# A change to a kernel

A Trainium2 kernel in raw Bass. Each change is traced through the code before it is run; then its result is given, and at the end why.

## The inputs

From the reference program:

~~~python
D_MODEL = 1024
BATCH = 1
SEQ = 1024
DEPTH = 1
DEC_BATCH = 1
DEC_SEQ = 64
PAST_LEN = 1024
CHUNK = 64
Q_BLOCK = 128
MIX_WIDTH = D_MODEL // 2
H_A = 4
DV_A = MIX_WIDTH // H_A
DK_A = DV_A // 2
QK_A = H_A * DK_A
GATE_RANK = 16
GATE_TAU = 16.0
H_B = 8
DH_B = MIX_WIDTH // H_B
N_BRANCH = 2
N_GROUPS = 4
EXPERTS_PER_GROUP = 8
N_EXPERTS = N_GROUPS * EXPERTS_PER_GROUP
TOP_K = 2
D_EXPERT = D_MODEL // 2
MOE_BLOCK = 128
RMS_EPS = 1e-6
SPLIT_POINTS = (QK_A, 2 * QK_A, 2 * QK_A + MIX_WIDTH, 2 * QK_A + 2 * MIX_WIDTH,
                2 * QK_A + 2 * MIX_WIDTH + GATE_RANK, 2 * QK_A + 3 * MIX_WIDTH + GATE_RANK,
                2 * QK_A + 4 * MIX_WIDTH + GATE_RANK, 2 * QK_A + 5 * MIX_WIDTH + GATE_RANK)
IN_WIDTH = 2 * QK_A + 5 * MIX_WIDTH + GATE_RANK + N_BRANCH * D_MODEL
kernel_name = 'gla_stickbreak_hmoe_stream_step'
_drawn_inputs = setup_inputs
def setup_inputs(seed: int = 0) -> dict:
    key = jax.random.key(seed)
    ks = jax.random.split(key, 24)
    f32 = jnp.float32
    def nrm(k, shape, scale):
        return jax.random.normal(k, shape, f32) * scale
    return {
        'x_prompt': nrm(ks[0], (BATCH, SEQ, D_MODEL), 1.0),
        'x_sample': nrm(ks[1], (DEC_BATCH, DEC_SEQ, D_MODEL), 1.0),
        'state_gla': nrm(ks[2], (DEPTH, DEC_BATCH, H_A, DK_A, DV_A), 0.5),
        'cache_sb_k': nrm(ks[3], (DEPTH, DEC_BATCH, PAST_LEN, H_B, DH_B), 1.0),
        'cache_sb_v': nrm(ks[4], (DEPTH, DEC_BATCH, PAST_LEN, H_B, DH_B), 1.0),
        'norm_mix_gain': 1.0 + nrm(ks[5], (DEPTH, D_MODEL), 0.02),
        'w_in': nrm(ks[6], (DEPTH, D_MODEL, IN_WIDTH), D_MODEL ** -0.5),
        'w_gla_gate_up': nrm(ks[7], (DEPTH, GATE_RANK, QK_A), GATE_RANK ** -0.5),
        'b_gla_gate': nrm(ks[8], (DEPTH, QK_A), 0.02),
        'gla_norm_gain': 1.0 + nrm(ks[9], (DEPTH, DV_A), 0.02),
        'w_branch': nrm(ks[10], (DEPTH, N_BRANCH, MIX_WIDTH, D_MODEL), MIX_WIDTH ** -0.5),
        'w_out': nrm(ks[11], (DEPTH, D_MODEL, D_MODEL), D_MODEL ** -0.5),
        'norm_ffn_gain': 1.0 + nrm(ks[12], (DEPTH, D_MODEL), 0.02),
        'w_router_group': nrm(ks[13], (DEPTH, D_MODEL, N_GROUPS), D_MODEL ** -0.5),
        'b_router_group': nrm(ks[14], (DEPTH, N_GROUPS), 0.01),
        'w_router_expert': nrm(ks[15], (DEPTH, D_MODEL, N_EXPERTS), D_MODEL ** -0.5),
        'b_router_expert': nrm(ks[16], (DEPTH, N_EXPERTS), 0.01),
        'w_exp_gate': nrm(ks[17], (DEPTH, N_EXPERTS, D_MODEL, D_EXPERT), D_MODEL ** -0.5),
        'w_exp_up': nrm(ks[18], (DEPTH, N_EXPERTS, D_MODEL, D_EXPERT), D_MODEL ** -0.5),
        'w_exp_down': nrm(ks[19], (DEPTH, N_EXPERTS, D_EXPERT, D_MODEL), D_EXPERT ** -0.5),
        'norm_final_gain': 1.0 + nrm(ks[20], (D_MODEL,), 0.02),
    }
def setup_inputs(seed=0):
    import zlib
    import numpy as np
    out = dict(_drawn_inputs(seed))
    spreads = {}
    factors = {'b_gla_gate': 6.45,
     'b_router_group': 4.42,
     'b_router_expert': 3.395,
     'norm_final_gain': 25.504,
     'gla_norm_gain': 3.158,
     'cache_sb_k': 2.791}
    for name, (base, spread) in spreads.items():
        noise = np.random.default_rng([zlib.crc32(name.encode()), seed]).standard_normal(out[name].shape)
        drawn = base * np.exp(spread * noise) if base else spread * noise
        out[name] = __import__('jax').numpy.asarray(drawn.astype(out[name].dtype))
    for name, factor in factors.items():
        out[name] = (out[name] * factor).astype(out[name].dtype)
    return out
~~~

## The kernel

This version passes the check below. Parts that the changes do not touch are left out, as marked.

~~~python
from contextlib import ExitStack
import numpy as np
import concourse.bass as bass
from concourse import mybir
P = 128
D = 1024
SEQ, DEC, PAST = 1024, 64, 1024
TILES = (SEQ + DEC + P - 1) // P
PROMPT_TILES = SEQ // P
ROWS = TILES * P
SAMPLE = TILES - 1
KD = D // P
MIX = D // 2
H_A, DV = 4, 128
DK = 64
QK = H_A * DK
# ... lines 17 to 20 left out
GROUPS, PER_GROUP, EXPERTS = 4, 8, 32
ROUTES = GROUPS + EXPERTS
FF = D // 2
EPS = 1e-6
N = 512
# ... lines 26 to 53 left out
    def __init__(self, engine, sem, start=0):
        self.engine, self.sem, self.start, self.count = engine, sem, start, 0
# ... lines 56 to 107 left out
def project(nc, s, io):
    RAW, PIECES, STAGES, BANKS = 4, 4, 6, 6
    PER_PIECE = KD // PIECES
    with ExitStack() as ctx:
        sb = lambda name, shape, dt=F32: ctx.enter_context(nc.sbuf_tensor(name, shape, dt))
        sem = semaphores(nc, ctx)
        ht_hi = sb("ht_hi", [P, KD, ROWS], F32R)
        ht_lo = sb("ht_lo", [P, KD, ROWS], F32R)
        w_raw = sb("w_raw", [P, RAW, PER_PIECE, N])
        w_hi = sb("w_hi", [P, 2, KD, N], F32R)
        w_lo = sb("w_lo", [P, 2, KD, N], F32R)
# ... lines 119 to 122 left out
        stat = sb("stat_mix", [P, 2, 3])
        square = w_raw[:, 0].rearrange("p k n -> p (k n)")
# ... lines 125 to 130 left out
        x_zeroed = sem("x_zeroed")
# ... lines 132 to 138 left out
        rooted = sem("rooted_mix")
# ... lines 140 to 142 left out
        w_loaded = [sem(f"w_loaded{j}") for j in range(RAW)]
        w_high = sem("w_high")
        w_split = sem("w_split")
# ... lines 146 to 153 left out
        def high_part(act, t):
            act.wait_ge(turned, t + 1)
            act.activation(ht_hi[:, :, t * P:(t + 1) * P], turned_banks(t), ACT.Copy).then_inc(ht_high, 1)
# ... lines 157 to 273 left out
        def _(pe):
# ... lines 275 to 298 left out
            for b, width in enumerate((N, N, P)):
                cols = slice(b * N, b * N + width)
# ... lines 301 to 306 left out
def stick(nc, s, io):
# ... lines 308 to 310 left out
    NAT_K, NAT_C, NATS = TILES, 2 * TILES, 2 * TILES + PROMPT_TILES
    GROUP_STARTS = list(range(0, NATS, 4))
# ... lines 313 to 342 left out
    with ExitStack() as ctx:
        sb = lambda name, shape, dt=F32: ctx.enter_context(nc.sbuf_tensor(name, shape, dt))
        sem = semaphores(nc, ctx)
# ... lines 346 to 382 left out
        def key_columns(i, a, n):
            first = NAT_C + a if i == SAMPLE and a < SAMPLE else NAT_K + a
# ... lines 385 to 430 left out
        def prep_columns(group):
            first = GROUP_STARTS[group]
            return first, min(4, NATS - first)
        def high_part(act, half, group, turn, turn_count):
            first, n = prep_columns(group)
            act.wait_ge(turned, turn_count)
            act.activation(qk_hi[:, half, first * P:(first + n) * P], t_bank[:, turn % TB, 0:n * P],
                           ACT.Copy).then_inc(high, 1)
        def output(act, body, u):
# ... lines 440 to 468 left out
        def _(dve):
# ... lines 470 to 472 left out
            def low_part(half, group, turn, high_count):
                first, n = prep_columns(group)
                cols = slice(first * P, (first + n) * P)
# ... lines 476 to 481 left out
            with dve.Fori(0, PAIRS // 2) as body:
                for ev in steps:
                    if ev["z"] is not None:
# ... lines 485 to 487 left out
                        at = ROWS - (i + 1) * P + a * P
# ... lines 489 to 508 left out
        def _(pool):
            pool.sem_inc(weighed, BETA)
            with pool.Fori(0, PAIRS // 2) as body:
                for u in range(PER_BODY):
                    _, _, i, a, n = work(u)
                    at = ROWS - (i + 1) * P + a * P
# ... lines 515 to 518 left out
                    pool.tensor_tensor(weight[:, u % W, 0:n * P], beta[:, u % BETA, 0:n * P],
                                       prod[:, unit_of(u) % PROD, at + 1:at + 1 + n * P], ALU.mult).then_inc(weighed, 1)
        @block.tensor
        def _(pe):
            pe.sem_inc(attended, WT)
            def prep(half, group, turn, moved_count):
                first, n = prep_columns(group)
# ... lines 526 to 532 left out
            with pe.Fori(0, PAIRS // 2) as body:
                for ev in steps:
# ... lines 535 to 566 left out
                    if ev["av"] is not None:
# ... lines 568 to 577 left out
                            last = pe.matmul(out, weight_t[:, u % WT, j * P:(j + 1) * P],
                                             nat_v[:, pair, v, head * DH:(head + 1) * DH],
                                             start=(a + n == i + 1 and j == 0), stop=(a == 0 and j == n - 1))
# ... lines 581 to 586 stand in the diff
    with ExitStack() as ctx:
        sb = lambda name, shape, dt=F32: ctx.enter_context(nc.sbuf_tensor(name, shape, dt))
        sem = semaphores(nc, ctx)
# ... lines 590 to 594 left out
        gain = sb("gain_gla", [P, DV])
# ... lines 596 to 608 left out
        square = sb("square_gla", [P, 2, MIX])
        stat = sb("stat_gla", [P, 3, TILES, H_A])
# ... lines 611 to 620 left out
        mixed, squared, summed_sq, rooted = sem("mixed_gla"), sem("squared_gla"), sem("summed_sq"), sem("rooted_gla")
# ... lines 622 to 645 left out
        def squares(act, t):
            act.wait_ge(mixed, t + 1)
            if t >= 2:
                act.wait_ge(summed_sq, t - 1)
            act.activation(square[:, t % 2], bank[:, t % 4], ACT.Square).then_inc(squared, 1)
        def state_step(dve, chain, t):
# ... lines 652 to 666 left out
            dve.tensor_scalar(state[:, j, 1], added[:, 1], ends[:, t, 1, 1:2], None, ALU.mult).then_inc(stated, 1)
        def output(dve, t):
# ... lines 669 to 700 left out
        def _(pe):
# ... lines 702 to 710 left out
            for t in range(TILES):
                spans = s.spans[:, 0:3:2] if t == SAMPLE else s.spans[:, 0:2]
                for g in range(G):
                    at = t * QK + g * P
# ... lines 715 to 740 left out
        def _(act):
# ... lines 742 to 746 left out
            for b, at, width in SPREAD:
                act.wait_ge(clamped, b + 1)
                cols = slice(at, at + width)
                act.activation(grow[:, cols], gate[:, cols], ACT.Exp).then_inc(grown, 1)
                act.activation(shrink[:, cols], gate[:, cols], ACT.Exp, scale=-1.0).then_inc(grown, 1)
# ... lines 752 to 757 left out
            for t in range(TILES):
# ... lines 759 to 762 left out
                for u in range(2):
                    rows = slice(u * DK, (u + 1) * DK)
                    act.activation(turned_q[rows, t, u], blocks[rows, 0:G], ACT.Copy).then_inc(turned_out, 1)
                act.activation(turned_k[:, t], blocks[:, G:2 * G], ACT.Copy).then_inc(turned_out, 1)
# ... lines 767 to 769 left out
        def _(dve):
            dve.wait_ge(small_in, 64)
            dve.wait_ge(gated, 1)
            for b, at, width in SPREAD:
                dve.tensor_tensor(gate[:, at:at + width], bank[:, b, 0:width],
                                  bias[:].rearrange("p a n -> p (a n)")[:, 0:width], ALU.add).then_inc(biased, 1)
            dve.memset(state[:, 0], 0.0).then_inc(state_zero, 1)
            dve.wait_ge(gate_act, 3)
            for b, at, width in SPREAD:
                cols = slice(at, at + width)
                dve.scalar_tensor_tensor(log_a[:, cols], gate[:, cols], 0.0, decay[:, cols], ALU.min,
                                         ALU.subtract).then_inc(log_done, 1)
# ... lines 782 to 787 left out
            for t in range(TILES + 2):
                if t < TILES:
                    cols = slice(t * QK, (t + 1) * QK)
                    dve.wait_ge(qkvr_in, 16 * TILES)
                    dve.wait_ge(grown, 2 * (t * QK // N + 1))
                    dve.scalar_tensor_tensor(q[:, t], q[:, t], DK ** -0.5, grow[:, cols], ALU.mult,
                                             ALU.mult).then_inc(scaled, 1)
                    dve.tensor_tensor(k[:, t], k[:, t], shrink[:, cols], ALU.mult).then_inc(scaled, 1)
                if 1 <= t <= TILES:
                    state_step(dve, chain, t - 1)
                if t >= 2:
# ... lines 799 to 805 left out
                    dve.tensor_tensor(att[:, u], clean[:, u % 2],
                                      s.causal[:].unsqueeze(1).to_broadcast([P, H_A, P]), ALU.mult).then_inc(masked, 1)
                    if u >= 2:
                        output(dve, u - 2)
            output(dve, TILES - 2)
            output(dve, TILES - 1)
        @block.gpsimd
# ... lines 813 to 840 stand in the diff
        m, m_b = sb("m", [P, D]), sb("m_b", [P, D])
        m_hi, m_lo = sb("m_hi", [P, KD, P], F32R), sb("m_lo", [P, KD, P], F32R)
        x_t, x_new, h_new = sb("x_t", [P, D]), sb("x_new", [P, D]), sb("h_new", [P, D])
        h_turned = sb("h_turned", [P, KD, P])
# ... lines 845 to 851 stand in the diff
        both = sb("both", [P, EXPERTS], BF16)
        place, picked = sb("place", [P, EXPERTS]), sb("picked", [P, 2, EXPERTS])
# ... lines 854 to 861 left out
        y = ctx.enter_context(nc.psum_tensor("y_bank", [P, 2, D], F32))
        turn = ctx.enter_context(nc.psum_tensor("turn_bank", [P, KD, P], F32))
# ... lines 864 to 870 stand in the diff
        opened, a_done, b_done, m_chain, m_done = (sem("gates_open"), sem("branch_a"), sem("branch_b"), sem("m_chain"),
                                                   sem("m_done"))
        m_turned, m_high, m_low, out_done = sem("m_turned"), sem("m_high"), sem("m_low"), sem("out_done")
        x_done, squared, meaned, rooted, h_done = (sem("x_done"), sem("squared_ffn"), sem("meaned"), sem("rooted_ffn"),
# ... lines 875 to 883 left out
        def load_tile(sp, t, kind, sample=False):
            if kind == "o":
                sp.dma_start(o_nat[:], io["mixed"][bass.ds(t * P, P), :]).then_inc(o_in, 16)
            elif kind == "gates":
                sp.dma_start(gates[:], io["projected"][bass.ds(t * P, P), COL_GATES:MAIN]).then_inc(gates_in, 16)
            else:
                src = io["x_rows"] if sample else io["x_prompt"]
                sp.dma_start(x_t[:], src[bass.ds(t * P, P), :]).then_inc(x_in, 16)
        def feed(sp, t, gates_next=True, o_after=True, output=True, x_next="prompt"):
# ... lines 893 to 898 left out
            if output:
                sp.wait_ge(x_done, t)
                sp.dma_start(io["x_mid"][bass.ds((t - 1) * P, P), :], x_new[:]).then_inc(x_stored, 16)
# ... lines 902 to 904 left out
                sp.dma_start(io["h_mid"][bass.ds((t - 1) * P, P), :], h_new[:]).then_inc(h_stored, 16)
        @block.sync
        def _(sp):
            load_tile(sp, 0, "o")
            load_tile(sp, 0, "gates")
# ... lines 910 to 918 stand in the diff
                    sp.dma_start(w_route[:], io["w_router"].rearrange("(k p) n -> p k n", p=P)).then_inc(small_in, 16)
            sp.wait_ge(o_turned, 1)
            load_tile(sp, 1, "o")
            feed(sp, 0, output=False)
            with sp.Fori(1, SAMPLE - 1) as t:
                feed(sp, t)
# ... lines 925 to 930 stand in the diff
            for n in range(D // N):
# ... lines 932 to 940 stand in the diff
                last = pe.transpose(turn[:, k], source[:, k * P:(k + 1) * P], s.ident[:])
            return last
# ... lines 943 to 951 stand in the diff
            turned(pe, h_new).then_inc(h_turned_s, 1)
        def route(pe, t):
            pe.wait_ge(h_out, t + 1)
            for k in range(KD):
                last = pe.matmul(route_out, h_turned[:, k], w_route[:, k], start=(k == 0), stop=(k == KD - 1))
# ... lines 957 to 960 left out
            pe.matmul(y[:, 1, EXPERTS:2 * EXPERTS], s.ones_b[:], both[:], start=True, stop=True).then_inc(counted, 1)
        def step_pe(pe, t, branches=True, o_next=True, output=True, routes=True):
# ... lines 963 to 968 stand in the diff
                pe.wait_ge(counts_read, t - 1)
            if branches:
# ... lines 971 to 977 stand in the diff
                pe.wait_ge(o_in, t * 16 + 32)
                turned(pe, o_nat).then_inc(o_turned, 1)
            if output:
                if routes:
                    pe.wait_ge(logits_read, t - 1)
                output_half(pe, 1).then_inc(out_done, 1)
            if branches:
# ... lines 985 to 991 left out
        def _(pe):
            pe.wait_ge(o_in, 16)
            turned(pe, o_nat).then_inc(o_turned, 1)
            pe.wait_ge(w_split, KD)
            step_pe(pe, 0, output=False, routes=False)
            pe.wait_ge(w_split, PIECES)
# ... lines 998 to 1004 left out
        def h_evac(act, t):
            act.wait_ge(h_turned_s, t + 1)
            act.activation(h_turned[:], turn[:], ACT.Copy).then_inc(h_out, 1)
        def step_act(act, t, branches=True, o_next=True, output=True, routes=True):
            if routes:
                h_evac(act, t - 2)
            if o_next:
                act.wait_ge(o_turned, t + 2)
                act.activation(o_hi[:], turn[:], ACT.Copy).then_inc(o_high, 1)
                act.wait_ge(gates_in, t * 16 + 32)
                act.activation(gates[:], gates[:], ACT.Sigmoid).then_inc(opened, 1)
            if branches:
                act.wait_ge(m_turned, t + 1)
                act.activation(m_hi[:], turn[:], ACT.Copy).then_inc(m_high, 1)
            if output:
                act.wait_ge(x_done, t)
                act.wait_ge(meaned, t)
                act.activation(square, x_new[:], ACT.Square, accum_out=stat[:, 0:1]).then_inc(squared, 1)
        @block.scalar
        def _(act):
# ... lines 1025 to 1027 left out
            for j in range(PIECES):
                if j == 1:
                    act.wait_ge(gates_in, 16)
# ... lines 1031 to 1039 stand in the diff
                step_act(act, t)
            step_act(act, SAMPLE, o_next=False)
            step_act(act, SAMPLE + 1, branches=False, o_next=False)
            step_act(act, SAMPLE + 2, branches=False, o_next=False, output=False)
        def first_peak(dve, chain, values, width, top, number, iota):
            chain.link(dve.tensor_reduce(top, values, X, ALU.max))
            chain.link(dve.tensor_scalar(cand[:, 0:width], values, top, 64.0, ALU.is_lt, ALU.mult))
            chain.link(dve.tensor_tensor(cand[:, 0:width], cand[:, 0:width], iota, ALU.add))
            chain.link(dve.tensor_reduce(number, cand[:, 0:width], X, ALU.min))
        def choose(dve, t, base):
# ... lines 1050 to 1069 left out
            dve.tensor_tensor(both[:], s.hot[:, bass.ds(t * 2, 1)].rearrange("p a e -> p (a e)"),
                              s.hot[:, bass.ds(t * 2 + 1, 1)].rearrange("p a e -> p (a e)"), ALU.add).then_inc(hot_done, 1)
            return chain.count
        def assign(dve, t, base):
# ... lines 1074 to 1076 left out
            dve.tensor_tensor(s.carry[:], s.carry[:], y[:, 1, EXPERTS:2 * EXPERTS], ALU.add).then_inc(counts_read, 1)
            chain.link(dve.tensor_tensor(picked[:], s.hot[:, bass.ds(t * 2, 2)],
                                         place[:].unsqueeze(1).to_broadcast([P, 2, EXPERTS]), ALU.mult))
            at = s.at[:, bass.ds(t * 2, 2)]
# ... lines 1081 to 1084 left out
            dve.scalar_tensor_tensor(slot[:, bass.ds(t, 1)].rearrange("p a k -> p (a k)"), slot_f[:, 0],
                                     s.nowhere[:, bass.ds(t, 1)], slot_f[:, 1], ALU.add, ALU.add).then_inc(slots_ready, 1)
            return chain.count
        ROUTE_LINKS, PLACE_LINKS = 21, 5
        def read_logits(dve, t):
            dve.wait_ge(routed, t + 1)
            dve.tensor_tensor(logits[:], route_out, b_route[:], ALU.add).then_inc(logits_read, 1)
        def step_dve(dve, t, branches=True, o_next=True, output=True, routes=True):
            if branches:
# ... lines 1094 to 1097 left out
                dve.wait_ge(b_done, t + 1)
                chain.link(dve.tensor_tensor(m_b[:], y[:, 1], gates[:, D:], ALU.mult))
                dve.tensor_tensor(m[:], m[:], m_b[:], ALU.add).then_inc(m_done, 1)
# ... lines 1101 to 1104 left out
            if o_next:
                dve.wait_ge(o_high, t + 2)
                dve.tensor_tensor(o_lo[:], turn[:], o_hi[:].bitcast(F32), ALU.subtract).then_inc(o_low, 1)
            if output:
# ... lines 1109 to 1111 left out
                dve.tensor_tensor(x_new[:], out[:], x_t[:], ALU.add).then_inc(x_done, 1)
            if branches:
                dve.wait_ge(m_high, t + 1)
                dve.tensor_tensor(m_lo[:], turn[:], m_hi[:].bitcast(F32), ALU.subtract).then_inc(m_low, 1)
            if output:
                dve.wait_ge(squared, t)
                dve.tensor_scalar(stat[:, 1:2], stat[:, 0:1], 1.0 / D, EPS, ALU.mult, ALU.add).then_inc(meaned, 1)
                dve.wait_ge(rooted, t)
                dve.wait_ge(h_stored, t * 16)
                dve.scalar_tensor_tensor(h_new[:], x_new[:], stat[:, 2:3], gain[:], ALU.mult, ALU.mult).then_inc(h_done, 1)
# ... lines 1122 to 1161 left out
        def _(dve):
# ... lines 1163 to 1165 left out
            for j in range(PIECES):
                if j == 1:
# ... lines 1168 to 1175 stand in the diff
            with dve.Fori(2, SAMPLE) as t:
                step_dve(dve, t)
            step_dve(dve, SAMPLE, o_next=False)
            step_dve(dve, SAMPLE + 1, branches=False, o_next=False)
            step_dve(dve, SAMPLE + 2, branches=False, o_next=False, output=False)
            late(dve)
        @block.gpsimd
        def _(pool):
# ... lines 1184 to 1186 left out
            for t in range(TILES + 1):
                if t < TILES:
                    pool.wait_ge(meaned, t + 2)
                    pool.tensor_tensor(stat[:, 2:3], stat[:, 1:2], s.root[:, 0:1], ALU.pow).then_inc(rooted, 1)
# ... lines 1191 to 1202 left out
def experts(nc, s, io):
    G0, U0, G1, U1, D0, D1 = range(6)
    HALF = KD // 2
    FK = FF // P
# ... lines 1207 to 1219 stand in the diff
        gu = ctx.enter_context(nc.psum_tensor("gu_bank", [P, 2, N], F32))
        y = ctx.enter_context(nc.psum_tensor("ye_bank", [P, D], F32))
        turn_x = ctx.enter_context(nc.psum_tensor("turn_x", [P, KD, P], F32))
        turn_a = ctx.enter_context(nc.psum_tensor("turn_a", [P, FK, P], F32))
# ... lines 1224 to 1226 left out
        x_zeroed = sem("x_nat_zeroed")
        loaded = [sem(f"we_loaded{j}") for j in range(6)]
# ... lines 1229 to 1234 left out
        y_moved, y_scattered = sem("y_moved"), sem("y_scattered")
        gather_set, scatter_set = sem("gather_set"), sem("scatter_set")
        gather_begun, scatter_begun = sem("gather_begun"), sem("scatter_begun")
        block = ctx.enter_context(nc.Block())
        def count_of(engine):
# ... lines 1240 to 1257 stand in the diff
                    load_piece(sp, j, b, b)
            end = count_of(sp)
            with sp.Fori(1, end - 2) as i:
                now, later = owner_of(sp, i), owner_of(sp, i + 2)
                for j, b, expert in ((D0, i, now), (G0, i + 2, later), (D1, i, now), (U0, i + 2, later),
                                     (G1, i + 2, later), (U1, i + 2, later)):
                    load_piece(sp, j, b, expert)
            for back in (2, 1):
                expert = owner_of(sp, end - back)
# ... lines 1267 to 1274 left out
        def gate_up(pe, i):
            pe.wait_ge(x_low, i + 1)
            pe.wait_ge(a_done, i)
            for j in (G0, U0, G1, U1):
                pe.wait_ge(split[j], i + 2)
                for kk in range(HALF):
                    k = (j // 2) * HALF + kk
                    cols = slice(kk * FF, (kk + 1) * FF)
# ... lines 1283 to 1287 left out
        def down(pe, i):
            pe.wait_ge(a_low, i + 1)
            pe.wait_ge(y_moved, i + 1)
            for j in (D0, D1):
                pe.wait_ge(split[j], i + 2)
                for kk in range(2):
                    k = (j - D0) * 2 + kk
                    for n in range(2):
                        cols = slice(kk * D + n * N, kk * D + (n + 1) * N)
# ... lines 1297 to 1308 left out
        def _(pe):
# ... lines 1310 to 1322 left out
                turn_hidden(pe, i)
            gate_up(pe, end - 1)
# ... lines 1325 to 1332 stand in the diff
                act.wait_ge(d_used, b * 2 + (j - D0 + 1))
            act.activation(w_hi[:, j], w_raw[:, j], ACT.Copy).then_inc(high[j], 1)
        def rows_high(act, i):
            act.wait_ge(x_turned, i + 1)
            act.wait_ge(gu_used, i * 4 + 4)
            act.activation(x_hi[:], turn_x[:], ACT.Copy).then_inc(x_high, 1)
# ... lines 1339 to 1342 left out
        def hidden_high(act, i):
            act.wait_ge(a_turned, i + 1)
            act.wait_ge(d_used, i * 2 + 2)
            act.activation(a_hi[:], turn_a[:], ACT.Copy).then_inc(a_high, 1)
        def move_y(act, i, first=False):
# ... lines 1348 to 1365 stand in the diff
            sigmoid(act, i)
            if not last:
                high_part(act, U1, i + 1)
                rows_high(act, i + 1)
        @block.scalar
        def _(act):
# ... lines 1372 to 1381 stand in the diff
            block_act(act, end - 1, last=True)
            hidden_high(act, end - 1)
            move_y(act, end - 2)
            high_part(act, D0, end - 1)
            high_part(act, D1, end - 1)
            move_y(act, end - 1)
        def low_part(engine, j, b):
            engine.wait_ge(high[j], b + 1)
            engine.tensor_tensor(w_lo[:, j], w_raw[:, j], w_hi[:, j].bitcast(F32), ALU.subtract).then_inc(split[j], 1)
        def rows_low(dve, i):
            dve.wait_ge(x_high, i + 1)
            dve.tensor_tensor(x_lo[:], turn_x[:], x_hi[:].bitcast(F32), ALU.subtract).then_inc(x_low, 1)
        def hide(dve, i):
            dve.wait_ge(sig_done, i + 1)
            dve.wait_ge(a_turned, i)
            dve.tensor_tensor(hidden[:], gu[:, 0], opened[:], ALU.mult).then_inc(gated, 1)
            dve.wait_ge(gated, i + 1)
            dve.tensor_tensor(hidden[:], hidden[:], gu[:, 1], ALU.mult).then_inc(a_done, 1)
        def hidden_low(dve, i):
            dve.wait_ge(a_high, i + 1)
            dve.tensor_tensor(a_lo[:], turn_a[:], a_hi[:].bitcast(F32), ALU.subtract).then_inc(a_low, 1)
        def block_dve(dve, i, hidden_before=True, last=False):
# ... lines 1404 to 1406 left out
            if not last:
                for j in (G0, U0, G1):
                    low_part(dve, j, i + 1)
            hide(dve, i)
            if not last:
                low_part(dve, U1, i + 1)
                rows_low(dve, i + 1)
        @block.vector
# ... lines 1415 to 1421 stand in the diff
            dve.tensor_copy(choice[:], table_t).then_inc(choice_ready, 1)
            dve.wait_ge(choice_ready, 1)
            dve.tensor_scalar(frame[:], choice[:], 1, None, ALU.arith_shift_right).then_inc(frame_ready, 1)
            end = count_of(dve)
            for j in (G0, U0, G1, U1):
                low_part(dve, j, 0)
            rows_low(dve, 0)
            block_dve(dve, 0, hidden_before=False)
# ... lines 1430 to 1435 left out
        def _(pool):
            pool.wait_ge(frame_ready, 1)
            pool.wait_ge(x_zeroed, 1)
            last_choice, last_frame = pool.to_reg(ASSIGNED - 1), pool.to_reg(SEQ + DEC - 1)
            end = count_of(pool)
            def gather(pool, i):
                pool.wait_ge(x_turned, i)
# ... lines 1443 to 1456 stand in the diff
            gather(pool, 2)
            low_part(pool, D1, 0)
            gather(pool, 3)
            with pool.Fori(2, end - 1) as i:
                scatter_y(pool, i - 2)
                low_part(pool, D1, i - 1)
                gather(pool, i + 2)
            scatter_y(pool, end - 3)
            low_part(pool, D1, end - 2)
            scatter_y(pool, end - 2)
            low_part(pool, D1, end - 1)
# ... lines 1468 to 1473 stand in the diff
        sem = semaphores(nc, ctx)
        x, rows = sb("x_final", [P, TILES, D]), sb("rows_final", [P, TILES, 2, D])
        square = sb("square_final", [P, D])
        gain = sb("gain_final", [P, D])
        share = sb("share", [P, TILES, GROUPS])
        total, weights = sb("total", [P, TILES]), sb("weights", [P, 2, TILES])
        stat = sb("stat_final", [P, 3, TILES])
# ... lines 1481 to 1483 left out
        added, squared, rooted, normed, stored = (sem("added"), sem("squared_final"), sem("rooted_final"),
# ... lines 1485 to 1502 left out
        def _(act):
# ... lines 1504 to 1506 left out
            for t in range(TILES):
# ... lines 1508 to 1511 left out
                act.activation(square[0:h], x[0:h, t], ACT.Square, accum_out=stat[0:h, 0, t:t + 1]).then_inc(squared, 1)
# ... lines 1513 to 1517 left out
        def _(pool):
            for t in range(TILES):
                h = slice(0, height(t))
                pool.wait_ge(squared, t + 1)
                pool.tensor_scalar(stat[h, 1, t:t + 1], stat[h, 0, t:t + 1], 1.0 / D, EPS, ALU.mult, ALU.add)\
                    .then_inc(rooted, 1)
                pool.wait_ge(rooted, 2 * t + 1)
                pool.tensor_tensor(stat[h, 2, t:t + 1], stat[h, 1, t:t + 1], s.root[h, 0:1], ALU.pow).then_inc(rooted, 1)
        @block.vector
        def _(dve):
# ... lines 1528 to 1531 left out
            dve.tensor_tensor(weights[:], weights[:], total[:].unsqueeze(1).to_broadcast([P, 2, TILES]),
                              ALU.mult).then_inc(weighted, 1)
            dve.wait_ge(weighted, 1)
            dve.wait_ge(gain_in, 16)
            for t in range(TILES + 1):
                if t < TILES:
                    h = slice(0, height(t))
                    dve.wait_ge(x_in[t], 32)
                    for k in range(2):
                        if k:
                            dve.wait_ge(added, 2 * t + 1)
                        dve.scalar_tensor_tensor(x[h, t], rows[h, t, k], weights[h, k, t:t + 1], x[h, t], ALU.mult,
                                                 ALU.add).then_inc(added, 1)
                if t:
                    u = t - 1
                    h = slice(0, height(u))
                    dve.wait_ge(rooted, 2 * u + 2)
                    dve.scalar_tensor_tensor(rows[h, u, 0], x[h, u], stat[h, 2, u:u + 1], gain[h], ALU.mult,
                                             ALU.mult).then_inc(normed, 1)
# ... lines 1551 to 1553 left out
class Shared:
    def __init__(self, nc, ctx):
        sb = lambda name, shape, dt=F32: ctx.enter_context(nc.sbuf_tensor(name, shape, dt))
# ... lines 1557 to 1560 left out
        self.spans, self.valid, self.nowhere = sb("spans", [P, 3]), sb("valid", [P, TILES]), sb("nowhere", [P, TILES])
        self.root, self.iota = sb("root", [P, H_A]), sb("iota", [P, EXPERTS + GROUPS])
        self.assignment, self.rank_t = sb("assignment", [P, TILES, 2], I32), sb("rank_t", [RANK, ROWS])
# ... lines 1564 to 1570 stand in the diff
    with ExitStack() as ctx:
        s = Shared(nc, ctx)
# ... lines 1573 to 1579 stand in the diff
    "k_sample": (1, 1, DEC, H_B, DH), "v_sample": (1, 1, DEC, H_B, DH),
}
def laid_out(inputs):
# ... lines 1583 to 1606 left out
    for name, shape in _OUTS.items():
# ... lines 1608 to 1611 left out
~~~

## The check

Each version is built for the chip and then run in the instruction-level simulator with its race detector on. The run must end, and the outputs must be finite and agree with the reference within bounds. A version can fail by a data race, a semaphore race, a deadlock, NaN or inf, wrong values, a read of memory that it has not written, or a refusal by the build. The simulator fills memory that was never written with NaN and refuses most reads of bytes that still belong to an earlier tile.

## Change 1, to the kernel above

~~~diff
--- before.py
+++ after.py
@@ -581,6 +581,7 @@
                         last.then_inc(attended, 1)
 def gla(nc, s, io):
     LIMIT = 40.0
+    AHEAD = 6
     G = 2
     WIDTH = TILES * QK
     SPREAD = [(b, b * N, min(N, WIDTH - b * N)) for b in range((WIDTH + N - 1) // N)]
@@ -813,28 +814,41 @@
         def _(pool):
             pool.memset(turned_q[:], 0.0).then_inc(zeroed, 1)
             pool.wait_ge(small_in, 64)
-            for t in range(TILES):
-                pool.wait_ge(summed_sq, t + 1)
-                pool.tensor_scalar(stat[:, 1, t], stat[:, 0, t], 1.0 / DV, EPS, ALU.mult, ALU.add).then_inc(rooted, 1)
-                pool.wait_ge(rooted, 2 * t + 1)
-                pool.tensor_tensor(stat[:, 2, t], stat[:, 1, t], s.root[:], ALU.pow).then_inc(rooted, 1)
+            def gains(t):
                 pool.wait_ge(opened, t + 1)
                 pool.tensor_tensor(swish[:, t], swish[:, t], r[:, t], ALU.mult).then_inc(swish_gain, 1)
                 pool.wait_ge(swish_gain, 2 * t + 1)
                 heads = swish[:, t].rearrange("p (h v) -> p h v", v=DV)
                 pool.tensor_tensor(heads, heads, gain[:].unsqueeze(1).to_broadcast([P, H_A, DV]),
                                    ALU.mult).then_inc(swish_gain, 1)
+            for t in range(AHEAD):
+                gains(t)
+            for t in range(TILES):
+                if t + AHEAD < TILES:
+                    gains(t + AHEAD)
+                pool.wait_ge(summed_sq, t + 1)
+                pool.tensor_scalar(stat[:, 1, t], stat[:, 0, t], 1.0 / DV, EPS, ALU.mult, ALU.add).then_inc(rooted, 1)
+                pool.wait_ge(rooted, 2 * t + 1)
+                pool.tensor_tensor(stat[:, 2, t], stat[:, 1, t], s.root[:], ALU.pow).then_inc(rooted, 1)
                 pool.wait_ge(swish_gain, 2 * t + 2)
                 pool.wait_ge(scaled_o, t + 1)
                 pool.tensor_tensor(swish[:, t], swish[:, t], normed[:, t % 2], ALU.mult).then_inc(gated_o, 1)
+def expert_piece(s, io, j, expert):
+    place = s.expert_raw[:, j]
+    if j < 4:
+        first = expert * D + (j // 2) * (D // 2)
+        source, width = (io["w_exp_gate"], io["w_exp_up"])[j % 2][bass.ds(first, D // 2), :], FF
+    else:
+        source, width = io["w_exp_down"][bass.ds(expert * FF + (j - 4) * (2 * P), 2 * P), :], D
+    return place.rearrange("p (k n) -> p k n", n=width), source.rearrange("(k p) n -> p k n", p=P)
 def merge(nc, s, io):
-    RAW, PIECES = 2, 2 * KD
+    PIECES = 2 * KD
     with ExitStack() as ctx:
         sb = lambda name, shape, dt=F32: ctx.enter_context(nc.sbuf_tensor(name, shape, dt))
         sem = semaphores(nc, ctx)
-        w_raw = sb("wm_raw", [P, RAW, D])
-        w_hi = sb("wm_hi", [P, 2, KD, D], F32R)
-        w_lo = sb("wm_lo", [P, 2, KD, D], F32R)
+        w_hi = [s.place(nc, f"wm_hi{w}", [P, KD, D], F32R, 2 * w * KD * D) for w in range(2)]
+        w_lo = [s.place(nc, f"wm_lo{w}", [P, KD, D], F32R, (2 * w + 1) * KD * D) for w in range(2)]
+        w_raw = [s.place(nc, f"wm_raw{w}", [P, KD, D], F32, (2 * w + 1) * KD * D) for w in range(2)]
         o_nat = sb("o_nat", [P, D])
         o_hi, o_lo = sb("o_hi", [P, KD, P], F32R), sb("o_lo", [P, KD, P], F32R)
         gates = sb("gates", [P, 2 * D])
@@ -845,7 +859,7 @@
         gain = sb("gain_ffn", [P, D])
         w_route, b_route = sb("w_route", [P, KD, ROUTES]), sb("b_route", [P, ROUTES])
         stat = sb("stat_ffn", [P, 3])
-        square = w_raw[:, 0]
+        square = sb("square_ffn", [P, D])[:]
         logits, open_l = sb("logits", [P, ROUTES]), sb("open_l", [P, EXPERTS])
         cand, peak = sb("cand", [P, EXPERTS]), sb("peak", [P, 4])
         group_hot = sb("group_hot", [P, GROUPS])
@@ -864,7 +878,7 @@
         out = ctx.enter_context(nc.psum_tensor("out_bank", [P, D], F32))
         route_out = out[:, N:N + ROUTES]
         small_in = sem("merge_small_in")
-        w_loaded = [sem(f"wm_loaded{j}") for j in range(RAW)]
+        w_loaded = [sem(f"wm_loaded{j}") for j in range(PIECES)]
         w_high, w_split = sem("wm_high"), sem("wm_split")
         o_in, gates_in, x_in = sem("o_in"), sem("gates_in"), sem("x_in_merge")
         o_turned, o_high, o_low = sem("o_turned"), sem("o_high"), sem("o_low")
@@ -910,9 +924,8 @@
             load_tile(sp, 0, "x")
             for j in range(PIECES):
                 src = (io["w_branch"], io["w_out"])[j // KD]
-                if j >= RAW:
-                    sp.wait_ge(w_split, j - RAW + 1)
-                sp.dma_start(w_raw[:, j % RAW], src[j % KD * P:(j % KD + 1) * P, :]).then_inc(w_loaded[j % RAW], 16)
+                sp.dma_start(w_raw[j // KD][:, j % KD], src[j % KD * P:(j % KD + 1) * P, :])\
+                    .then_inc(w_loaded[j], 16)
                 if j == 0:
                     sp.dma_start(gain[:], io["norm_ffn_gain"].partition_broadcast(P)).then_inc(small_in, 16)
                     sp.dma_start(b_route[:], io["b_router"].partition_broadcast(P)).then_inc(small_in, 16)
@@ -925,6 +938,9 @@
             feed(sp, SAMPLE - 1, o_after=False)
             feed(sp, SAMPLE, gates_next=False, o_after=False, x_next="sample")
             feed(sp, SAMPLE + 1, gates_next=False, o_after=False, x_next=None)
+            sp.wait_ge(b_done, TILES)
+            for j in range(6):
+                sp.dma_start(*expert_piece(s, io, j, 0)).then_inc(s.first_loaded, 16)
             sp.wait_ge(x_stored, 16 + 16 * TILES)
             sp.wait_ge(h_stored, 16 + 16 * TILES)
         def branch(pe, which):
@@ -932,9 +948,9 @@
                 cols = slice(n * N, (n + 1) * N)
                 for k in range(which * KD // 2, (which + 1) * KD // 2):
                     first, final = k % 4 == 0, k % 4 == 3
-                    pe.matmul(y[:, which, cols], o_hi[:, k], w_hi[:, 0, k, cols], start=first, stop=False)
-                    pe.matmul(y[:, which, cols], o_hi[:, k], w_lo[:, 0, k, cols], start=False, stop=False)
-                    last = pe.matmul(y[:, which, cols], o_lo[:, k], w_hi[:, 0, k, cols], start=False, stop=final)
+                    pe.matmul(y[:, which, cols], o_hi[:, k], w_hi[0][:, k, cols], start=first, stop=False)
+                    pe.matmul(y[:, which, cols], o_hi[:, k], w_lo[0][:, k, cols], start=False, stop=False)
+                    last = pe.matmul(y[:, which, cols], o_lo[:, k], w_hi[0][:, k, cols], start=False, stop=final)
             return last
         def turned(pe, source):
             for k in range(KD):
@@ -943,9 +959,9 @@
         def output_half(pe, n):
             cols = slice(n * N, (n + 1) * N)
             for k in range(KD):
-                pe.matmul(out[:, cols], m_hi[:, k], w_hi[:, 1, k, cols], start=(k == 0), stop=False)
-                pe.matmul(out[:, cols], m_hi[:, k], w_lo[:, 1, k, cols], start=False, stop=False)
-                last = pe.matmul(out[:, cols], m_lo[:, k], w_hi[:, 1, k, cols], start=False, stop=(k == KD - 1))
+                pe.matmul(out[:, cols], m_hi[:, k], w_hi[1][:, k, cols], start=(k == 0), stop=False)
+                pe.matmul(out[:, cols], m_hi[:, k], w_lo[1][:, k, cols], start=False, stop=False)
+                last = pe.matmul(out[:, cols], m_lo[:, k], w_hi[1][:, k, cols], start=False, stop=(k == KD - 1))
             return last
         def turn_h(pe, t):
             pe.wait_ge(h_done, t + 1)
@@ -963,6 +979,9 @@
             if branches:
                 pe.wait_ge(o_low, t + 1)
                 branch(pe, 0).then_inc(a_done, 1)
+            if output and not branches:
+                pe.wait_ge(m_low, t)
+                output_half(pe, 0)
             if routes:
                 pe.wait_ge(m_low, t if branches else TILES)
                 turn_h(pe, t - 2)
@@ -971,7 +990,7 @@
                 branch(pe, 1).then_inc(b_done, 1)
             if routes:
                 route(pe, t - 2)
-            if output:
+            if output and branches:
                 pe.wait_ge(m_low, t)
                 output_half(pe, 0)
             if o_next:
@@ -1031,9 +1050,9 @@
                     act.activation(gates[:], gates[:], ACT.Sigmoid).then_inc(opened, 1)
                     act.wait_ge(o_turned, 1)
                     act.activation(o_hi[:], turn[:], ACT.Copy).then_inc(o_high, 1)
-                act.wait_ge(w_loaded[j % RAW], 16 * (j // RAW + 1))
-                act.activation(w_hi[:, j // KD, j % KD], w_raw[:, j % RAW], ACT.Copy).then_inc(w_high, 1)
-            act.wait_ge(w_split, PIECES)
+                act.wait_ge(w_loaded[j], 16)
+                act.activation(w_hi[j // KD][:, j % KD], w_raw[j // KD][:, j % KD],
+                               ACT.Copy).then_inc(w_high, 1)
             step_act(act, 0, output=False, routes=False)
             step_act(act, 1, routes=False)
             with act.Fori(2, SAMPLE) as t:
@@ -1168,8 +1187,8 @@
                     dve.wait_ge(o_high, 1)
                     dve.tensor_tensor(o_lo[:], turn[:], o_hi[:].bitcast(F32), ALU.subtract).then_inc(o_low, 1)
                 dve.wait_ge(w_high, j + 1)
-                dve.tensor_tensor(w_lo[:, j // KD, j % KD], w_raw[:, j % RAW], w_hi[:, j // KD, j % KD].bitcast(F32),
-                                  ALU.subtract).then_inc(w_split, 1)
+                dve.tensor_tensor(w_lo[j // KD][:, j % KD], w_raw[j // KD][:, j % KD],
+                                  w_hi[j // KD][:, j % KD].bitcast(F32), ALU.subtract).then_inc(w_split, 1)
             dve.wait_ge(small_in, 48)
             step_dve(dve, 0, output=False, routes=False)
             step_dve(dve, 1, routes=False)
@@ -1207,13 +1226,13 @@
     with ExitStack() as ctx:
         sb = lambda name, shape, dt=F32: ctx.enter_context(nc.sbuf_tensor(name, shape, dt))
         sem = semaphores(nc, ctx)
-        w_raw = sb("we_raw", [P, 6, 4 * N])
-        w_hi, w_lo = sb("we_hi", [P, 6, 4 * N], F32R), sb("we_lo", [P, 6, 4 * N], F32R)
-        x_nat = sb("x_nat", [P, D])
+        w_raw, w_hi = s.expert_raw, s.place(nc, "we_hi", [P, 6, 4 * N], F32R, 2 * KD * D)
+        w_lo = sb("we_lo", [P, 6, 4 * N], F32R)
+        x_nat = s.place(nc, "x_nat", [P, D], F32, 24 * N)[:]
+        y_out = s.place(nc, "y_out", [P, D], F32, 24 * N + D)[:]
         x_hi, x_lo = sb("x_hi", [P, KD, P], F32R), sb("x_lo", [P, KD, P], F32R)
         opened, hidden = sb("opened", [P, FF]), sb("hidden", [P, FF])
         a_hi, a_lo = sb("a_hi", [P, FK, P], F32R), sb("a_lo", [P, FK, P], F32R)
-        y_out = sb("y_out", [P, D])
         table_i, table_f = sb("table_i", [BLOCKS + 1, P], I32), sb("table_f", [BLOCKS + 1, P])
         choice, frame = sb("choice", [P, BLOCKS + 1], I32), sb("frame", [P, BLOCKS + 1], I32)
         gather_at, scatter_at = sb("gather_at", [P, 1], I32), sb("scatter_at", [P, 1], I32)
@@ -1240,18 +1259,11 @@
             return engine.value_load(s.owner[0:1, BLOCKS + 1:BLOCKS + 2], min_val=0, max_val=BLOCKS - EXPERTS) + EXPERTS
         def load_piece(sp, j, b, expert):
             sp.wait_ge(split[j], b + 1)
-            if j < D0:
-                part = (io["w_exp_gate"], io["w_exp_up"])[j % 2][bass.ds(expert * D + (j // 2) * (HALF * P), HALF * P), :]
-            else:
-                part = io["w_exp_down"][bass.ds(expert * FF + (j - D0) * (2 * P), 2 * P), :]
-            sp.dma_start(w_raw[:, j].rearrange("p (k n) -> p k n", n=FF if j < D0 else D),
-                         part.rearrange("(k p) n -> p k n", p=P)).then_inc(loaded[j], 16)
+            sp.dma_start(*expert_piece(s, io, j, expert)).then_inc(loaded[j], 16)
         def owner_of(sp, b):
             return sp.value_load(s.owner[0:1, bass.ds(b, 1)], min_val=0, max_val=EXPERTS - 1)
         @block.sync
         def _(sp):
-            for j in (G0, U0, G1, U1, D0, D1):
-                load_piece(sp, j, 0, 0)
             sp.dma_start(table_i[:], io["slot_table"].rearrange("(b p) a -> b (p a)", p=P)).then_inc(table_in, 16)
             for b in (1, 2):
                 for j in (G0, U0, G1, U1):
@@ -1325,8 +1337,11 @@
             down(pe, end - 2)
             turn_hidden(pe, end - 1)
             down(pe, end - 1)
-        def high_part(act, j, b):
-            act.wait_ge(loaded[j], b * 16 + 16)
+        def high_part(act, j, b, first=False):
+            if first:
+                act.wait_ge(s.first_loaded, 16 * 6)
+            else:
+                act.wait_ge(loaded[j], b * 16)
             if j < D0:
                 act.wait_ge(gu_used, b * 4 + (j + 1))
             else:
@@ -1348,18 +1363,18 @@
             act.wait_ge(d_used, i * 2 + 4)
             if not first:
                 act.wait_ge(y_scattered, i * 16)
-            act.activation(y_out[:], y[:], ACT.Copy).then_inc(y_moved, 1)
-        def block_act(act, i, hidden_before=True, y_before=True, first_y=False, last=False):
+            act.activation(y_out, y[:], ACT.Copy).then_inc(y_moved, 1)
+        def block_act(act, i, hidden_before=True, y_before=True, first_y=False, last=False, first=False):
             if hidden_before:
                 hidden_high(act, i - 1)
             if y_before:
                 move_y(act, i - 2, first_y)
             if hidden_before:
-                high_part(act, D0, i - 1)
+                high_part(act, D0, i - 1, first)
             if not last:
                 high_part(act, G0, i + 1)
             if hidden_before:
-                high_part(act, D1, i - 1)
+                high_part(act, D1, i - 1, first)
             if not last:
                 high_part(act, U0, i + 1)
                 high_part(act, G1, i + 1)
@@ -1372,10 +1387,10 @@
             end = count_of(act)
             act.sem_inc(y_moved, 1)
             for j in (G0, U0, G1, U1):
-                high_part(act, j, 0)
+                high_part(act, j, 0, first=True)
             rows_high(act, 0)
             block_act(act, 0, hidden_before=False, y_before=False)
-            block_act(act, 1, y_before=False)
+            block_act(act, 1, y_before=False, first=True)
             block_act(act, 2, first_y=True)
             with act.Fori(3, end - 1) as i:
                 block_act(act, i)
@@ -1415,7 +1430,7 @@
         def _(dve):
             for j in range(6):
                 dve.sem_inc(split[j], 1)
-            dve.memset(x_nat[:], 0.0).then_inc(x_zeroed, 1)
+            dve.memset(x_nat, 0.0).then_inc(x_zeroed, 1)
             dve.wait_ge(table_in, 16)
             dve.tensor_copy(table_f[:], table_i[:]).then_inc(table_cast, 1)
             dve.wait_ge(table_turned, 1)
@@ -1443,14 +1458,14 @@
                 pool.tensor_copy(gather_at[:], frame[:, bass.ds(i, 1)]).then_inc(gather_set, 1)
                 pool.wait_ge(gather_set, i + 1)
                 pool.sem_inc(gather_begun, 1)
-                pool.indirect_dma_start(x_nat[:], None, io["h_mid"], bass.IndirectOffsetOnAxis(ap=gather_at[:], axis=0),
+                pool.indirect_dma_start(x_nat, None, io["h_mid"], bass.IndirectOffsetOnAxis(ap=gather_at[:], axis=0),
                                         bounds_check=last_frame, oob_is_err=False).then_inc(gathered, 16)
             def scatter_y(pool, i):
                 pool.wait_ge(y_moved, i + 2)
                 pool.tensor_copy(scatter_at[:], choice[:, bass.ds(i, 1)]).then_inc(scatter_set, 1)
                 pool.wait_ge(scatter_set, i + 1)
                 pool.sem_inc(scatter_begun, 1)
-                pool.indirect_dma_start(io["expert_rows"], bass.IndirectOffsetOnAxis(ap=scatter_at[:], axis=0), y_out[:], None,
+                pool.indirect_dma_start(io["expert_rows"], bass.IndirectOffsetOnAxis(ap=scatter_at[:], axis=0), y_out, None,
                                         bounds_check=last_choice, oob_is_err=False).then_inc(y_scattered, 16)
             gather(pool, 0)
             gather(pool, 1)
@@ -1468,6 +1483,13 @@
             scatter_y(pool, end - 1)
             pool.wait_ge(y_scattered, end * 16)
             pool.wait_ge(gathered, end * 16 + 16)
+def feed_forward(nc, s, io):
+    with ExitStack() as ctx:
+        s.room_at = nc.sbuf_base
+        ctx.enter_context(nc.sbuf_tensor("weights_room", [P, 4, KD * D], F32))
+        s.expert_raw = s.place(nc, "we_raw", [P, 6, 4 * N], F32, 0)
+        merge(nc, s, io)
+        experts(nc, s, io)
 def final(nc, s, io):
     with ExitStack() as ctx:
         sb = lambda name, shape, dt=F32: ctx.enter_context(nc.sbuf_tensor(name, shape, dt))
@@ -1564,7 +1586,10 @@
         self.group_rel, self.gap = sb("group_rel", [P, TILES, GROUPS]), sb("gap", [P, TILES])
         self.number, self.hot = sb("number", [P, 2 * TILES]), sb("hot", [P, 2 * TILES, EXPERTS])
         self.at, self.carry = sb("at", [P, 2 * TILES]), sb("carry", [P, EXPERTS])
+        self.first_loaded = ctx.enter_context(nc.semaphore("we_first_loaded"))
         self.owner = sb("owner", [1, BLOCKS + 2], I32)
+    def place(self, nc, name, shape, dt, at):
+        return nc.alloc_sbuf_tensor_at(name, shape, dt, offset=self.room_at + 4 * at)
 def build(nc, ins, outs):
     scratch = {n: nc.dram_tensor(n, shape, dt, kind="Internal").ap() for n, (shape, dt) in SCRATCH.items()}
     io = {**ins, **outs, **scratch}
@@ -1573,7 +1598,7 @@
         constants(nc, s)
         for stage in STAGES:
             stage(nc, s, io)
-STAGES = (project, stick, gla, merge, experts, final)
+STAGES = (project, stick, gla, feed_forward, final)
 _OUTS = {
     "y_prompt": (1, SEQ, D), "y_sample": (1, DEC, D), "gla_prompt": (1, 1, H_A, DK, DV),
     "k_prompt": (1, 1, SEQ, H_B, DH), "v_prompt": (1, 1, SEQ, H_B, DH), "gla_sample": (1, 1, H_A, DK, DV),
~~~

### Trace

1. Hunks in order.
- gla: new constant `AHEAD = 6`. The Pool loop is split into `gains(t)` (swish, `swish_gain`) run ahead, with the `rooted` pair afterwards.
- New `expert_piece` builds the destination and source of one expert weight piece.
- merge: `w_hi`, `w_lo`, `w_raw` become lists of placed tensors, with raw at the same offset as lo. `square` gets its own tensor. `w_loaded` grows from 2 to 16 semaphores. The SP waits on `w_split` and the ACT wait `w_split, PIECES` go.
- merge SP: after `b_done >= TILES`, six DMAs on `s.first_loaded`.
- merge PE: `output_half(pe, 0)` moves before `turn_h` when `branches` is false.
- experts: `w_raw`, `w_hi`, `x_nat`, `y_out` are placed; the first six loads go; `high_part` waits change.
- `feed_forward` allocates `weights_room`; `Shared` gets `first_loaded` and `place`.

2. gla Pool counts. `gains(0)` makes `swish_gain` 1, waits for 1, makes 2. `gains(6)` waits 13 after the increment to 13. The final multiply for t=0 waits 2, already met by its own slice's second write; t=8 waits 18, the total. `rooted` still goes 1, 2 for t=0 and waits 2t+1. Every `gains` comes after `small_in` 64, so `gain` is loaded as before. Trips: t=0 runs `gains(6)`, t=2 runs `gains(8)`, t=3 to 8 run none; nine calls in all.

3. Could this deadlock? Pool now needs `opened` 7 before it produces `rooted` 1. DVE's `output(0)`, reached at t=4, may need `rooted`. That is a cycle only if ACT gives `opened` inside its tile loop behind DVE's later progress. The ACT lines 752 to 757, before the loop, and 759 to 762, inside it, are left out. The printed loop lines hold only the turned copies, and six unprinted lines stand between the Exp pass and the loop. The place of the sigmoid is not printed, so this stays an open risk without a shown fault.

4. Room layout in fp32 elements. KD*D = 8192. hi0 0..8192, lo0/raw0 8192..16384, hi1 16384..24576, lo1/raw1 24576..32768; the room is 4*8192 = 32768. `we_raw` is 6*2048 = 12288: 0..12288. `x_nat` 12288..13312, `y_out` 13312..14336. `we_hi` 16384..28672. No two live expert tensors overlap.

5. Is raw over lo safe? Piece j: the DMA writes `w_raw[j // KD][:, j % KD]` and raises `w_loaded[j]` to 16. ACT waits for 16, reads it and writes hi, then `w_high` j+1. DVE waits for `w_high` j+1 and subtracts onto the same bytes, same offsets, one element per element. A later piece lands in another 4 KiB row, so the removed SP wait guarded only the two-slot ring. j=0, 7, 8, 15 give slots (0,0), (0,7), (1,0), (1,7). PE reads `w_lo` only after `w_split` KD, then PIECES. Exact in-place overlap, unlike the partial overlap the Trainium skill's VectorE page warns of, leaves each element read before its own write.

6. The removed ACT wait `w_split, PIECES` protected `square`, which was raw slot 0. `square` now has its own 4 KiB. Does the wait cover anything else? `step_act(act, 0)` rewrites `o_hi` after `o_turned` 2, which PE raises after both branches of tile 0; `m_hi` waits `m_turned`. Nothing printed leans on the removed wait.

7. Prefetch into 0..12288 overwrites hi0 and the first four k rows of lo0. Their last readers are the `branch` calls of tile 8. `branch(pe, 1).then_inc(b_done, 1)` gives 9 = TILES. The Trainium skill's TensorE page states that matmuls complete in program order, so branch 0 is finished too. ACT's and DVE's conversion accesses precede `w_split`, on which PE waited. Of the placed weights, step 9 reads only `w_hi[1]` and `w_lo[1]`, and step 10 reads none. SP's wait on `b_done` follows its feeds and nothing waits on the prefetch inside merge, so no cycle forms.

8. PE reorder. Steps with output and no branches: t = 9 only, if PE mirrors the ACT and DVE calls. `output_half(pe, 0)` writes `out[:, 0:512]`, one bank. Who last read it? DVE's `x_new = out + x_t` in step 8 (`x_done` 8). The old order had `turn_h` waiting `h_done` 8 first. The new order has `m_low >= 9`. In `step_dve(8)` the x_new instruction comes before the `m_lo` subtraction that makes `m_low` 9, and the VectorE queue is strict FIFO by the PSUM page. Hence `m_low` 9 covers the read of `out`.

9. Same reorder, other bank: `route` uses `out[:, 512:548]`, the second bank, so its `start` clears no bits of the first. Logits reading there does not meet the half-0 write. `output_half(pe, 1)` still waits `logits_read` 8. `m_hi` and `m_lo` are not rewritten at t=9. `turn_h` still waits `m_low` TILES = 9.

10. Expert counts. Block 0: `first_loaded` reaches 6*16 = 96 and the wait is for 96, the full total, so no partial mix satisfies it. G0, U0, G1, U1 use `first=True`; D0, D1 get it in `block_act(act, 1)`. Its `high_part(act, G0, 2)` has no flag and waits `loaded` 32: loads b=1 and b=2 have given 32. `block_act(2)` waits D0 `loaded` 16 for b=1, given by SP at i=1. The last, b=end-1, waits (end-1)*16, which is the number of loads left. `load_piece` b=1 waits `split` 2: DVE's initial 1 plus low part 0 by DVE or Pool, so the prefetched bytes were consumed.

11. `expert_piece` shapes: j<4: rows 512 = 4*128, width 512, 2048 per partition; j=4, 5: 256 rows, width 1024, 2048. Offsets match the removed code (HALF*P = 512). Expert 0 as before.

12. First writes of placed tensors: `we_raw` by DMA under that name, `we_hi` by ACT, `x_nat` by DVE memset then gather behind `x_zeroed`, `y_out` by `move_y`. The memset range 12288.. does not touch the in-flight prefetch. The old tiles there ended with merge, at the same stage change that every stage's memory relies on.

13. Space. merge: 136 KiB became 132. experts: room 131072 + `we_lo` 49152 + x_hi/x_lo 8192 + opened/hidden 4096 + a_hi/a_lo 4096 + tables 1024 + choice/frame about 400 = about 198030. The SBUF page gives about 208 KiB = 212992, leaving 14960 for Shared. Printed Shared parts: `rank_t` 4608, `hot` 2304, and about 900 of small ones; ident, causal and the ones add about 1300. That is about 9100; the lines left out prevent an exact total, and about 5.8 KB remains. Semaphores rise by 14 in merge, and printed names stay under the 256 on the core, of which some are reserved.

14. Weighing. The riskiest new access is the early `output_half(pe, 0)` over `out`, closed by `pe.wait_ge(m_low, t)` and the DVE order. The prefetch over hi0 is closed by `sp.wait_ge(b_done, TILES)`. Remaining doubts are the unprinted place of `opened` and the unprinted part of Shared. The forecast is a pass.

Verdict before the run: it passes the check (chance of passing: 79 in 100).

### Result

The version was refused by the build.

~~~text
AssertionError: SBUF tensor we_raw_5420 offset=27180 not aligned to 32
  line 1634, in kernel: build(nc, ins, outs)
  line 1600, in build: stage(nc, s, io)
  line 1490, in feed_forward: s.expert_raw = s.place(nc, "we_raw", [P, 6, 4 * N], F32, 0)
  line 1592, in place: return nc.alloc_sbuf_tensor_at(name, shape, dt, offset=self.room_at + 4 * at)
~~~

## Trying a fix

The build refuses `we_raw` because its offset 27180 is not a multiple of 32: 27180 = 849 * 32 + 12. `expert_raw` is placed at `at` = 0, so `self.room_at + 4 * at` is `nc.sbuf_base` unchanged. The added line `s.room_at = nc.sbuf_base` takes the end of the tensors allocated so far as the room's start without rounding it. All other placements share that base, and their own offsets, 4096 bytes times a whole number, are aligned; each would keep the remainder 12. The repair must round the base up, to 27200, which mends every placement at once. The room must also hold the shift: unless its own start is rounded, 131072 bytes from 27180 end 20 bytes before the last placed tensor does. Eight more fp32 elements cover any rounding to 32.

~~~diff
--- before.py
+++ after.py
@@ -1486,6 +1486,6 @@
 def feed_forward(nc, s, io):
     with ExitStack() as ctx:
-        s.room_at = nc.sbuf_base
-        ctx.enter_context(nc.sbuf_tensor("weights_room", [P, 4, KD * D], F32))
+        s.room_at = (nc.sbuf_base + 31) // 32 * 32
+        ctx.enter_context(nc.sbuf_tensor("weights_room", [P, 4 * KD * D + 8], F32))
         s.expert_raw = s.place(nc, "we_raw", [P, 6, 4 * N], F32, 0)
         merge(nc, s, io)
~~~

Every placement now starts at 27200 plus a multiple of 4096, and the room reaches at least 158284, past the last placed byte at 158272. Space is the main new doubt: 27180 plus about 198030 for experts is about 225242 with the pad. That fits 224 KiB, 229376, but only if the base already counts the 16 KiB scratch, which is likely. The unprinted place of `opened` remains a deadlock risk. A pass is more likely than not. Chance of passing: 80 in 100.

The patched version passed the check.

The pass confirms that rounding the base up aligns all the placements; nothing was run on a chip. The patch cures the fault for the check and keeps the whole change, giving up only 32 bytes per partition. The need for the eight extra elements is not proven. That the base counts the 16 KiB scratch was a guess, which the pass agrees with but does not show.

## Why change 1 failed

The deciding rule comes from the builder's message: a tensor placed by explicit offset must start at a multiple of 32. Before the change the printed SBUF tensors were taken with `nc.sbuf_tensor`, so no printed line computed an SBUF address. The last tensor taken in `Shared`, `owner` `[1, BLOCKS + 2]`, 204 bytes, likely left the base uneven; nothing rounds `nc.sbuf_base` up after it.

On a chip. The build refuses this version, so no program exists and nothing reaches a chip.

The trace in hindsight. The forecast was wrong. Step 4 laid the room out only in elements relative to its start and never asked what `s.room_at` was in bytes, or whether a tensor may be placed there. Step 12 asked which access comes first on the placed tensors, again not where they start. `sb("owner", [1, BLOCKS + 2], I32)` and `self.room_at + 4 * at` suggest that the base need not be a round number, though the allocator's own rounding is not printed; the number 32 itself is a builder rule that the printed code does not give.

Step 13 estimated Shared at "about 9100" bytes, well below the base in the message; how much of that base is Shared, and how much may be reserved below it, is not shown. With the step's own 198030 for experts, the addresses would end at about 225210, above the 212992 it used as the limit. The patched version builds, so either the sum is too high or 212992 is not a limit on addresses counted this way; the step's margin of 5.8 KB is not confirmed. Step 3 left the place of `opened` open; the patched version has the same Pool order and passed.

To carry over. When a change places tensors at explicit offsets computed from the allocator's current position, work out that position in bytes after the small tensors before it, and check it against the builder's alignment (32 bytes here), not only the layout relative to the base.
